# A change to a kernel

A Trainium2 kernel in Tile. Each change is traced through the code before it is run; then its result is given, and at the end why.

## The inputs

From the reference program:

~~~python
D_MODEL = 1024
BATCH = 1
SEQ = 256
DEPTH = 1
ML_HEADS = 4
ML_DQK = 128
ML_DV = 256
CONV_K = 4
RET_HEADS = 4
RET_DQK = 128
RET_DV = 256
ROPE_BASE = 10000.0
CHUNK = 128
N_EXPERTS = 32
TOP_K = 4
D_EXPERT = D_MODEL
SWIGLU_LIMIT = 7.0
SWIGLU_ALPHA = 1.702
EXPERT_BLOCK = 256
EPS = 1e-5
ML_QK_W = ML_HEADS * ML_DQK
ML_V_W = ML_HEADS * ML_DV
RET_QK_W = RET_HEADS * RET_DQK
RET_V_W = RET_HEADS * RET_DV
IN_SIZES = (2 * ML_QK_W, ML_V_W, ML_V_W, 2 * ML_HEADS, RET_QK_W, RET_QK_W, RET_V_W, RET_V_W, D_MODEL, D_MODEL)
D_IN = sum(IN_SIZES)
kernel_name = "hybrid_mlstm_retention_moe_adaln"
_drawn_inputs = setup_inputs
def setup_inputs(seed: int = 0) -> dict:
    key = jax.random.key(seed)
    ks = jax.random.split(key, 24)
    D, L, E, F = D_MODEL, DEPTH, N_EXPERTS, D_EXPERT
    nrm = lambda k, shape, s: jax.random.normal(k, shape, jnp.float32) * s
    x = nrm(ks[0], (BATCH, SEQ, D), 1.0)
    c = nrm(ks[1], (BATCH, D), 1.0)
    offsets = jax.random.randint(ks[2], (BATCH, 1), 0, 1024, dtype=jnp.int32)
    positions = offsets + jnp.arange(SEQ, dtype=jnp.int32)[None, :]
    b_i = -1.0 + nrm(ks[8], (L, ML_HEADS), 0.1)
    b_f = jnp.linspace(3.0, 6.0, ML_HEADS, dtype=jnp.float32)[None, :] + nrm(ks[9], (L, ML_HEADS), 0.1)
    return {
        "x": x,
        "c": c,
        "positions": positions,
        "w_ada": nrm(ks[3], (L, D, 6 * D), 0.5 * D ** -0.5),
        "b_ada": nrm(ks[4], (L, 6 * D), 0.02),
        "norm_mix_g": 1.0 + nrm(ks[5], (L, D), 0.02),
        "w_in": nrm(ks[6], (L, D, D_IN), D ** -0.5),
        "conv_w": nrm(ks[7], (L, CONV_K, 2 * ML_QK_W), CONV_K ** -0.5),
        "conv_b": nrm(ks[10], (L, 2 * ML_QK_W), 0.02),
        "b_if": jnp.concatenate([b_i, b_f], axis=-1),
        "ml_norm_g": 1.0 + nrm(ks[11], (L, ML_V_W), 0.02),
        "ret_norm_g": 1.0 + nrm(ks[12], (L, RET_V_W), 0.02),
        "w_branch_ml": nrm(ks[13], (L, ML_V_W, D), ML_V_W ** -0.5),
        "w_branch_ret": nrm(ks[14], (L, RET_V_W, D), RET_V_W ** -0.5),
        "w_out": nrm(ks[15], (L, D, D), D ** -0.5),
        "norm_ffn_g": 1.0 + nrm(ks[16], (L, D), 0.02),
        "w_router": nrm(ks[17], (L, D, E), D ** -0.5),
        "b_router": nrm(ks[18], (L, E), 0.01),
        "w_gate_up": nrm(ks[19], (L, E, D, 2 * F), D ** -0.5),
        "b_gate_up": nrm(ks[20], (L, E, 2 * F), 0.02),
        "w_down": nrm(ks[21], (L, E, F, D), F ** -0.5),
        "b_down": nrm(ks[22], (L, E, D), 0.02),
        "norm_final_g": 1.0 + nrm(ks[23], (D,), 0.02),
    }
def setup_inputs(seed=0):
    import zlib
    import numpy as np
    out = dict(_drawn_inputs(seed))
    spreads = {}
    factors = {'norm_mix_g': 7.214,
     'conv_b': 64.0,
     'ml_norm_g': 64.0,
     'ret_norm_g': 8.0,
     'norm_ffn_g': 13.699,
     'b_router': 28.898,
     'b_gate_up': 31.96,
     'b_down': 64.0,
     'norm_final_g': 8.572,
     'conv_w': 4.174}
    for name, (base, spread) in spreads.items():
        noise = np.random.default_rng([zlib.crc32(name.encode()), seed]).standard_normal(out[name].shape)
        drawn = base * np.exp(spread * noise) if base else spread * noise
        out[name] = __import__('jax').numpy.asarray(drawn.astype(out[name].dtype))
    for name, factor in factors.items():
        out[name] = (out[name] * factor).astype(out[name].dtype)
    return out
~~~

## The kernel

This version passes the check below. Parts that the changes do not touch are left out, as marked.

~~~python
import math
from contextlib import ExitStack
import numpy as np
import concourse.bass as bass
import concourse.tile as tile
from concourse import mybir
from concourse.bass import ds
from concourse._compat import with_exitstack
F32 = mybir.dt.float32
F32R = mybir.dt.float32r
BF16 = mybir.dt.bfloat16
I32 = mybir.dt.int32
U32 = mybir.dt.uint32
AF = mybir.ActivationFunctionType
OP = mybir.AluOpType
AX = mybir.AxisListType
PSUM = bass.MemoryType.PSUM
D = 1024
T = 256
H = 4
DK = 128
DV = 256
E = 32
K = 4
CAP = 64
EPS = 1e-5
QS = DK ** -0.5
BIG = 3.0e38
ALPHA = 1.702
LIMIT = 7.0
TAIL = ((0, 256), (256, 384), (384, 512))
def const_a(c):
    p = np.arange(128)
    ident = np.eye(128, dtype=np.float32)
    iota = np.broadcast_to(np.arange(1, 65, dtype=np.float32), (128, 64))
    before = (p[:, None] < p[None, :]).astype(np.float32)
    quad = ((p % 32) == 0).astype(np.float32)[:, None]
    thirds = ((p[:, None] % 32 == np.arange(32)[None]) & (p[:, None] < 96)).astype(np.float32)
    return np.ascontiguousarray(np.concatenate([ident, iota, before, quad, c[0].reshape(128, 8), thirds], axis=1))
def const_b():
    s = np.arange(128, dtype=np.float64)
    lg = np.log((1.0 - 2.0 ** (-5.0 - np.arange(H, dtype=np.float32))).astype(np.float64))
    rel = s[None, :] - s[:, None]
    causal = np.where(rel >= 0, 0.0, -1e30)
    decay = np.where(rel[:, None, :] >= 0, np.exp(lg[None, :, None] * np.maximum(rel, 0.0)[:, None, :]), 0.0) * QS
    kdec = np.exp(lg[None, :] * (127.0 - s)[:, None]) * QS
    qdec = np.broadcast_to(np.exp(lg[:, None] * (s + 1.0)[None, :])[None], (128, H, 128))
    inv = np.broadcast_to(10000.0 ** (-np.arange(64) / 64.0), (128, 64))
    parts = [causal, decay.reshape(128, -1), kdec, qdec.reshape(128, -1), inv]
    return np.ascontiguousarray(np.concatenate(parts, axis=1).astype(np.float32))
def rsqrt(nc, dst, v, t):
    nc.scalar.activation(t, v, AF.Sqrt)
    nc.vector.reciprocal(dst, t)
    nc.vector.tensor_mul(t, dst, dst)
    nc.vector.tensor_mul(t, t, v)
    nc.vector.tensor_scalar(t, t, -0.5, 1.5, op0=OP.mult, op1=OP.add)
    nc.vector.tensor_mul(dst, dst, t)
class Weight:
    def __init__(self, tiles, dim=1):
        self.tiles, self.dim = tiles, dim
    def __getitem__(self, at):
        at = list(at) + [slice(None)] * (3 - len(at))
        i = at[self.dim]
        size = (8, 512)[self.dim - 1] // 2
        n, off = divmod(i if isinstance(i, int) else i.start, size)
        at[self.dim] = off if isinstance(i, int) else slice(off, off + i.stop - i.start)
        assert isinstance(i, int) or off + i.stop - i.start <= size
        return self.tiles[n][tuple(at)]
class Pairs:
    def __init__(self, tiles):
        self.tiles = tiles
    def __getitem__(self, at):
        q, k, cs = at
        off = q * 2048 + k % 4 * 512
        return self.tiles[k // 4][:, off + cs.start:off + cs.stop]
class Pieces(Pairs):
    def __getitem__(self, at):
        q, k, cs = at
        width = cs.stop - cs.start
        assert (cs.start, cs.stop) in TAIL
        tile, off = divmod(8 * cs.start, 2048)
        step, row = divmod(k, 512 // width)
        off = (off if tile else 0) * 2 + step * 1024 + q * 512 + row * width
        return self.tiles[tile][:, off:off + width]
@with_exitstack
def block(ctx, tc, I, out, dbg=None):
    nc = tc.nc
    pe, dve, act, pool, sp = nc.tensor, nc.vector, nc.scalar, nc.gpsimd, nc.sync
    dbg = dbg or (lambda name, ap: None)
    cst = ctx.enter_context(tc.tile_pool(name="cst", bufs=1))
    bctx = ExitStack()
    big = bctx.enter_context(tc.tile_pool(name="big", bufs=1))
    def sb(pool_, shape, name, dt=F32, tag=None, bufs=None):
        return pool_.tile(shape, dt, name=name, tag=tag or name, bufs=bufs)
    def f32v(ap):
        return ap.bitcast(F32)
    NAMES = ("W0", "W1", "W2", "W3", "Z", "U3", "U5", "U6", "U1", "U2", "U4")
    ready = {f"W{i}{h}": 0 for i in range(4) for h in "ab"}
    MORE = {"U1": 4, "U2": 8, "U4": 8}
    for name in NAMES:
        for h in "ba":
            size = 2048 + (MORE.get(name, 0) if h == "a" else 0)
            big.tile([128, size], F32, name=f"first{name}{h}", tag=name + h)
    clock = [0]
    def region(tag, shape, name, dt=F32):
        return big.tile(shape, dt, name=name, tag=tag)
    def free(*tags):
        for tag in tags:
            ready[tag] = clock[0] + 0.5
    def place(tags, name, dim=1):
        clock[0] += 1
        for tag in tags:
            if tag in ready:
                ready[tag] = clock[0]
        half = [128, 4, 512] if dim == 1 else [128, 8, 256]
        return Weight([region(tag, half, name + h) for tag, h in zip(tags, "ab")], dim)
    def whole():
        return {n: max(ready[n + "a"], ready[n + "b"]) for n in NAMES if n + "a" in ready and n + "b" in ready}
    def oldest():
        free = whole()
        name = min(free, key=lambda n: (free[n], n))
        return [name + "a", name + "b"]
    def flat(t):
        return t.rearrange("p a b -> p (a b)")
    def wslot(src, name, dim=1):
        w = place(oldest(), name, dim)
        for i, t in enumerate(w.tiles):
            sp.dma_start(flat(t), src(i))
        return w
    LO, HI = slice(0, 4), slice(4, 8)
# ... lines 131 to 153 left out
    BADA, GMIX, GFFN, CW, CB, GML, GRET, GFIN = 0, 48, 56, 64, 96, 104, 112, 120
    def row_of(col8, dst, name, psum):
        for hf in range(2):
            p = psum(f"{name}{hf}")
            for q in range(4):
                k = hf * 4 + q
                pe.transpose(p[:, q * 128:(q + 1) * 128], col8[:, k:k + 1].to_broadcast([128, 128]), ident)
            act.activation(dst[:, hf * 512:(hf + 1) * 512], p, AF.Copy)
    ps = ctx.enter_context(tc.tile_pool(name="ps", bufs=2, space=PSUM))
    mm, tr, at = (lambda name, tag=tag, bufs=bufs: ps.tile([128, 512], F32, name=name, tag=tag, bufs=bufs)
                  for tag, bufs in (("mm", 4), ("tr", 2), ("at", 2)))
    def row_sum(row, z):
        p = tr(f"rs{z}")
        pe.matmul(p, ones, row[:, z * 512:(z + 1) * 512], start=True, stop=True)
        act.activation(row[:, z * 512:(z + 1) * 512], p, AF.Copy)
    def bias(p, e, n, rows=slice(0, CAP), c0=0, c1=512):
        pe.matmul(p[rows, :c1 - c0], id3[:, e:e + 1].to_broadcast([96, CAP]), bex[:, n, c0:c1], start=True, stop=False, skip_group_check=True)
    with ExitStack() as mctx:
        m2 = mctx.enter_context(tc.tile_pool(name="rout", bufs=1))
        m = mctx.enter_context(tc.tile_pool(name="mix", bufs=1))
        parts_h, parts_l = (region("Z" + h, [128, 2048], "parts" + h, F32R) for h in "ab")
        steps_ = {"h": 0, "l": 0}
        def part_of(which, shape):
            i = steps_[which] % 4 * 512
            steps_[which] += 1
            t = (parts_h if which == "h" else parts_l)[:, i:i + 512]
            return t.rearrange("p (a b) -> p a b", a=shape[1])
# ... lines 181 to 183 left out
        def t2(name):
            ring[0] += 1
            i = ring[0] % 3 * 512
            return U6b[:, i:i + 512]
        wada = {}
        def load_ada(j, tag, q):
            if j not in wada:
                wada[j] = place(["U2a", "U1b"] if j == 1 else [tag + "a", tag + "b"], f"wada{j}", 2)
            for i in range(2):
                cs = slice(i * 1024, (i + 1) * 1024)
                sp.dma_start(flat(wada[j].tiles[q])[:, cs], ada(j)(q)[:, cs])
        wfirst = [place([f"W{z}a", f"W{z}b"], f"wfirst{z}") for z in range(3)]
        def load_first(z, s):
            h, cs = s // 2, slice(s % 2 * 1024, (s % 2 + 1) * 1024)
            sp.dma_start(flat(wfirst[z].tiles[h])[:, cs], win(z)(h)[:, cs])
        sp.dma_start(ca, I["const_a"])
        U2b = region("U2b", [128, 1988], "U2b")
        hfs = [U2b[:, i * 256:(i + 1) * 256] for i in range(3)]
        cb = U2b[:, 768:1988]
        rv = cb[:, 0:128]
        sp.dma_start(rv, I["rows"])
        for t in range(2):
            sp.dma_start(x[:, t], I["x"][0, t * 128:(t + 1) * 128])
        SCALE = ((2, "U3", 0), (2, "U3", 1), (3, "W3", 0), (3, "W3", 1))
        SHIFT = ((0, "U4", 0), (0, "U4", 1), (1, "U2a", 0), (1, "U2a", 1))
# ... lines 209 to 216 left out
            if s < 3:
                load_ada(*SHIFT[s + 1])
        clock[0] = 1
        for i, z in enumerate((3, 0, 1, 2)):
            ready.update({f"W{z}a": i, f"W{z}b": i})
        csil = sb(m, [128, 8], "csil")
        crep = cb[:, 128:384].rearrange("p (k r) -> p k r", k=8)
        mod = sb(m, [128, 48], "mod")
        pool.memset(tri[:, 1], 1.0)
        def ada_cols(j, part, rhs, c0=0, n=4):
            p2 = tr(f"adac{j}{c0}")
            for q in range(n):
                pe.matmul(p2[:, q:q + 1], part[:, q * 128:(q + 1) * 128], rhs, start=True, stop=True)
            i = 4 * j + c0
            dve.tensor_add(mod[:, i:i + n], p2[:, :n], cols[:, BADA + i:BADA + i + n])
        def ada_mm(j, tag, q):
            p = tr(f"ada{j}{q}")
            for r in range(2):
                for g in range(4):
                    k = r * 4 + g
                    pe.matmul(p[g * 32:(g + 1) * 32, :256], crep[:, k], wada[j][:, k, q * 256:(q + 1) * 256],
                              start=r == 0, stop=r == 1)
            part = t2(f"part{j}{q}")
            dve.tensor_copy(part[:, :128], p[:, :128])
            act.activation(part[:, 128:256], p[:, 128:256], AF.Copy)
            return lambda: ada_cols(j, part, quad, 2 * q, 2)
        def row_seed(dst, off):
            pool.memset(dst, 0.0)
            sp.dma_start(dst[0:1], I["b_ada"][:, off:off + D])
        def ada_dve(js):
            for j in js:
                w = wslot(ada(j), f"wada{j}")
                row = {4: gm, 5: gm, 10: gf, 11: gf}.get(j)
                if row is not None:
                    part = row[:, (j % 2) * 512:(j % 2 + 1) * 512]
                else:
                    part = U6b[:, 1536:2048]
                for k in range(8):
                    if k or row is not None:
                        dve.scalar_tensor_tensor(part, w[:, k], csil[:, k:k + 1], part, op0=OP.mult, op1=OP.add)
                    else:
                        dve.tensor_scalar(part, w[:, 0], csil[:, 0:1], None, op0=OP.mult)
                    yield
                if row is None:
                    ada_cols(j, part, ones[:, 0:1])
        row_seed(gf, 5 * D)
        later = ada_dve([6, 7, 8, 9, 4, 5, 10, 11])
        def some(n):
            for _ in range(n):
                next(later, None)
        U1a = region("U1a", [128, 2052], "U1a")
        Cs = U1a[:, 0:1028].rearrange("p (h d) -> p h d", h=H)
        EX = U1a[:, 1028:2052]
        nSf = region("U2a", [128, 2056], "nS")
        nS = nSf.rearrange("p (c h d) -> p c h d", c=2, h=H)
        U1b = region("U1b", [128, 1920], "U1b")
        kw = U1b[:, 0:512].rearrange("p (h j) -> p h j", h=H)
        qi = U1b[:, 512:1024].rearrange("p (h j) -> p h j", h=H)
        SR = U1b[:, 1024:1280]
        gc = U1b[:, 1280:1536].rearrange("p (c q) -> p c q", c=2)
        cs_ = U1b[:, 1536:1664].rearrange("p (t i) -> p t i", t=2)
        sn_ = U1b[:, 1664:1920].rearrange("p (t s i) -> p t s i", t=2, s=2)
        U3a = region("U3a", [128, 2048], "U3a")
        U3b = region("U3b", [128, 2048], "U3b")
        U4a = region("U4a", [128, 2056], "U4a")
        vE = U4a.rearrange("p (c h d) -> p c h d", c=2, h=H)
        rvv = region("U4b", [128, 2, D], "rvv")
        hH, hL = (region("U5" + h, [128, 8, T], "h" + h, F32R) for h in "ab")
        def split_high(w, name):
            wh = part_of("h", w.shape)
            act.activation(wh, w, AF.Copy)
            return w, wh, name
        def split_low(w, wh, name):
            wl = part_of("l", w.shape)
            dve.tensor_sub(wl, w, f32v(wh))
            return wh, wl
        def split(w, name):
            return split_low(*split_high(w, name))
        def products1(o, k, part, a, i=0):
            wh, wl = part
            for t in range(2):
                tk = slice(t * 128, (t + 1) * 128)
                pe.matmul(o[t], a[0][:, k, tk], wh[:, i], start=k == 0, stop=False)
                pe.matmul(o[t], a[0][:, k, tk], wl[:, i], start=False, stop=False)
                pe.matmul(o[t], a[1][:, k, tk], wh[:, i], start=False, stop=k == 7)
        def products(o, w, name, a, row=None, cs=slice(0, 512)):
            n = cs.stop - cs.start
            per = 512 // n
            for q in range(0, 8, per):
                wq = w[:, q:q + per, cs]
                if row is not None:
                    dve.tensor_tensor(wq, wq, row.rearrange("p (o n) -> p o n", o=1).to_broadcast([128, per, n]), op=OP.mult)
                part = split(wq, f"{name}q{q}")
                for i in range(per):
                    products1(o, q + i, part, a, i)
        def proj1(src, name, a):
            w = wslot(src, name)
            o = [mm(f"{name}_p{t}") for t in range(2)]
            products(o, w, name, a)
            return o
        def productsT(o, k, part):
            wh, wl = part
            for b in range(4):
                dst = o[b // 2][:, (b % 2) * 256:(b % 2 + 1) * 256]
                cs = slice(b * 128, (b + 1) * 128)
                st = k == 0 and b % 2 == 0
                pe.matmul(dst, wh[:, 0, cs], hH[:, k], start=st, stop=False, skip_group_check=True)
                pe.matmul(dst, wl[:, 0, cs], hH[:, k], start=False, stop=False, skip_group_check=True)
                pe.matmul(dst, wh[:, 0, cs], hL[:, k], start=False, stop=k == 7, skip_group_check=True)
        hh = (hH, hL)
        qT, kT = (U3a[:, z * 1024:(z + 1) * 1024].rearrange("p (h j) -> p h j", h=H) for z in range(2))
        r1 = sb(m, [128, 3, 2], "r1")
        xn = y
        msc = sb(m, [128, 8], "msc")
        xnT = U1a[:, 0:8 * T].rearrange("p (k j) -> p k j", k=8)
        wq0, wq1, wv0 = wfirst
        def scale(s):
            ks = slice(2 * s, 2 * s + 2)
            dve.scalar_tensor_tensor(msc[:, ks], mod[:, 8 + 2 * s:10 + 2 * s], 1.0,
                                     cols[:, GMIX + 2 * s:GMIX + 2 * s + 2], op0=OP.add, op1=OP.mult)
        def modulated(k):
            hf = hfs[k % 3]
            dve.tensor_scalar(hf, xnT[:, k], msc[:, k:k + 1], mod[:, k:k + 1], op0=OP.mult, op1=OP.add)
            act.activation(hH[:, k], xnT[:, k], AF.Identity, bias=mod[:, k:k + 1], scale=msc[:, k:k + 1])
            dve.tensor_sub(hL[:, k], hf, f32v(hH[:, k]))
        pool.memset(vE[:, :, :, DV:DV + 1], 1.0)
        wif = sb(m, [128, 8, 8], "wif")
        sp.dma_start(flat(wif), I["wif"])
        bif = sb(m, [128, 1], "bif")
        for q in range(2):
            sp.dma_start(bif[q * 32:q * 32 + 4], I["b_if"][0, q * 4:q * 4 + 4].rearrange("(a o) -> a o", o=1))
        post = sb(m, [128, 2], "post", I32)
        sp.dma_start(post, I["positions"][0].rearrange("(t p) -> p t", p=128))
        causal = cb[:, 0:128]
        decay = cb[:, 128:640]
        kdec = cb[:, 640:644]
        qdec = cb[:, 644:1156]
        inv = cb[:, 1156:1220]
        wifs = sb(m, [128, 2, 416], "wifs", F32R, tag="gm")
        pool.memset(f32v(wifs), 0.0)
        EX4 = EX.rearrange("p (c h j) -> p c h j", c=2, h=H)
        EX2 = EX.rearrange("p (c hj) -> p c hj", c=2)
        G = nSf[:, 0:6 * T].rearrange("p (i j) -> p i j", i=6)
        rqk = [U3b[:, z * 1024:(z + 1) * 1024].rearrange("p (t h j) -> p t h j", t=2, h=H) for z in range(2)]
        held = {}
        def advance(steps, n=1):
            for _ in range(n if steps else 0):
                next(steps, None)
        def chain_of(*gens):
            for g in gens:
                yield from g
        def both(*gens):
            gens = list(gens)
            while gens:
                gens = [g for g in gens if next(g, 0) is None]
                yield
        def slow(gen):
            for _ in gen:
                yield
                yield
        def conv(z):
            cv = {}
            def taps(b):
                o = oqk[z]
                src = o[b // 2][:, (b % 2) * 256:(b % 2 + 1) * 256]
                return z * 4 + b, src, lambda j: cols[:, CW + j * 8 + z * 4 + b:CW + j * 8 + z * 4 + b + 1]
            for b in range(6):
                if b < 4:
                    c8, src, tap = taps(b)
                    cv[b] = hfs[c8 % 3]
                    act.activation(cv[b], src, AF.Identity, bias=cols[:, CB + c8:CB + c8 + 1], scale=tap(3))
                if b > 1:
                    act.activation((qT, kT)[z][:, b - 2], cv[b - 2], AF.Silu)
                if 0 < b < 5:
                    c8, src, tap = taps(b - 1)
                    for j in range(3):
                        d = 3 - j
                        dve.scalar_tensor_tensor(cv[b - 1][:, d:], src[:, :T - d], tap(j), cv[b - 1][:, d:], op0=OP.mult, op1=OP.add)
                    yield
        def gate_weights():
            step = lambda part, q: wifs[:, part, q * 32:q * 32 + 288].rearrange("p (k c) -> p k c", c=36)[:, :, 0:4]
            for q in range(2):
                s = slice(q * 4, q * 4 + 4)
                act.activation(step(0, q), wif[:, :, s], AF.Copy)
                dve.tensor_sub(step(1, q), wif[:, :, s], f32v(step(0, q)))
        def gate_products():
            fi = held["fi"] = tr("fi")
            for k in range(8):
                wifh, wifl = (wifs[:, i, 36 * k:36 * k + 128] for i in range(2))
                pe.matmul(fi[:, :T], wifh, hH[:, k], start=k == 0, stop=False)
                pe.matmul(fi[:, :T], wifl, hH[:, k], start=False, stop=False)
                pe.matmul(fi[:, :T], wifh, hL[:, k], start=False, stop=k == 7)
        def tables():
            posf = sb(m, [128, 2], "posf")
            dve.tensor_copy(posf, post)
            ang = t2("ang").rearrange("p (i j) -> p i j", i=4)
            for t in range(2):
                dve.tensor_scalar(ang[:, 0, t * 64:(t + 1) * 64], inv, posf[:, t:t + 1], None, op0=OP.mult)
            MAGIC = 12582912.0
            C1 = 6.28125
            C2 = float(np.float32(np.float32((2 * math.pi - C1) * 2 ** 21).astype(np.int32) / 2.0 ** 21))
            C3 = float(np.float32(2 * math.pi - C1 - C2))
            dve.tensor_scalar(ang[:, 1], ang[:, 0], 1.0 / (2 * math.pi), MAGIC, op0=OP.mult, op1=OP.add)
            dve.tensor_scalar(ang[:, 1], ang[:, 1], MAGIC, None, op0=OP.subtract)
            for cc in (C1, C2, C3):
                dve.scalar_tensor_tensor(ang[:, 0], ang[:, 1], -cc, ang[:, 0], op0=OP.mult, op1=OP.add)
            PI = 3.1415925
            dve.tensor_scalar(ang[:, 0], ang[:, 0], PI, -PI, op0=OP.min, op1=OP.max)
            two = lambda ap: ap.rearrange("p (t i) -> p t i", t=2)
            act.activation(sn_[:, :, 1], two(ang[:, 0]), AF.Sin)
            act.activation(ang[:, 2], ang[:, 0], AF.Sin, scale=0.5)
            yield
            dve.tensor_mul(ang[:, 3], ang[:, 2], ang[:, 2])
            dve.tensor_scalar(cs_, two(ang[:, 3]), -2.0, 1.0, op0=OP.mult, op1=OP.add)
            dve.tensor_scalar(sn_[:, :, 0], sn_[:, :, 1], -1.0, None, op0=OP.mult)
        def gates():
            fi = held["fi"]
            fr, hd = slice(32, 36), slice(0, 4)
            f_, u_, w_, l_, c_ = (G[fr, i] for i in range(5))
            on = G[fr, 5]
            pool.memset(on, 1.0)
            pool.memset(SR, 0.0)
            dve.tensor_scalar(f_, fi[fr, :T], bif[fr], None, op0=OP.add)
            dve.scalar_tensor_tensor(u_, f_, -1.0, f_, op0=OP.mult, op1=OP.max)
            act.activation(u_, u_, AF.Exp, scale=-1.0)
            yield
            dve.tensor_scalar(w_, u_, 1.0, None, op0=OP.add)
            act.activation(l_, w_, AF.Ln)
            dve.scalar_tensor_tensor(c_, w_, 1.0, u_, op0=OP.subtract, op1=OP.subtract, reverse1=True)
            dve.reciprocal(w_, w_)
            dve.tensor_mul(c_, c_, w_)
            yield
            dve.tensor_add(l_, l_, c_)
            dve.scalar_tensor_tensor(f_, f_, 0.0, l_, op0=OP.min, op1=OP.subtract)
            acum = U1a[0:4, 0:1024].rearrange("p (i j) -> p i j", i=4)
            a_, g_, M_, mt_ = (acum[:, i] for i in range(4))
            mp = sb(m, [4, 2], "mp")
            for c in range(2):
                cs = slice(c * 128, (c + 1) * 128)
                dve.tensor_tensor_scan(a_[:, cs], on[:, cs], f_[:, cs], initial=0.0, op0=OP.mult, op1=OP.add)
            dve.scalar_tensor_tensor(g_, fi[hd, :T], bif[hd], a_, op0=OP.add, op1=OP.subtract)
            yield
            dve.tensor_tensor_scan(M_[:, :128], g_[:, :128], g_[:, :128], initial=0.0, op0=OP.max, op1=OP.max)
            dve.tensor_add(mp[:, 0:1], a_[:, 127:128], M_[:, 127:128])
            dve.tensor_tensor_scan(M_[:, 128:], g_[:, 128:], g_[:, 128:], initial=mp[:, 0:1], op0=OP.max, op1=OP.max)
            dve.tensor_scalar(mp[:, 1:2], M_[:, 127:128], -1.0, None, op0=OP.mult)
            dve.tensor_add(mt_, a_, M_)
            dve.tensor_copy(SR[0:4], M_)
            dve.tensor_copy(SR[32:36], g_)
            act.activation(SR[64:68], mt_, AF.Exp, scale=-1.0)
            act.activation(SR[96:100, :128], g_[:, :128], AF.Exp, bias=mp[:, 1:2])
            act.activation(SR[96:100, 128:], M_[:, 128:], AF.Exp, bias=mp[:, 0:1], scale=-1.0)
        def gates_to_columns():
            gp = tr("gcp")
            for c in range(2):
                pe.transpose(gp[:, c * 128:(c + 1) * 128], SR[:, c * 128:(c + 1) * 128], ident)
            dve.tensor_copy(gc, gp[:, :256].rearrange("p (c q) -> p c q", c=2))
            yield
        def values(z, o):
            for t in range(2):
                act.activation(vE[:, t, 2 * z:2 * z + 2, :DV], o[t].rearrange("p (h d) -> p h d", h=2), AF.Copy)
        def weights_of_scores():
            for hp in range(2):
                p = at(f"Mb{hp}")
                for q in range(2):
                    h = 2 * hp + q
                    pe.matmul(p[:, q * 256:(q + 1) * 256], ident[:, h:h + 1].to_broadcast([128, 128]), SR,
                              start=True, stop=True)
                held[hp] = p
            yield
            for hp in range(2):
                for q in range(2):
                    h = 2 * hp + q
                    for c in range(2):
                        dve.scalar_tensor_tensor(EX4[:, c, h], held[hp][:, q * 256 + c * 128:q * 256 + (c + 1) * 128],
                                                 gc[:, c, 32 + h:33 + h], causal, op0=OP.subtract, op1=OP.min, reverse0=True)
                yield
            for c in range(2):
                act.activation(EX2[:, c], EX2[:, c], AF.Exp)
            p = tr("kTr")
            for h in range(H):
                pe.transpose(p[:, h * 128:(h + 1) * 128], kT[:, h, :128], ident)
            dve.tensor_tensor(kw, p.rearrange("p (h j) -> p h j", h=H),
                              gc[:, 0, 96:100].rearrange("p (h o) -> p h o", o=1).to_broadcast([128, H, 128]), op=OP.mult)
            yield
            for c in range(2):
                cs = slice(c * 128, (c + 1) * 128)
                p = at(f"S{c}")
                for h in range(H):
                    pe.matmul(p[:, h * 128:(h + 1) * 128], kT[:, h, cs], qT[:, h, cs], start=True, stop=True)
                dve.scalar_tensor_tensor(EX2[:, c], p, QS, EX2[:, c], op0=OP.mult, op1=OP.mult)
                yield
            p = at("qib")
            for h in range(H):
                pe.matmul(p[:, h * 128:(h + 1) * 128], ident[:, 96 + h:97 + h].to_broadcast([128, 128]), SR[:, 128:],
                          start=True, stop=True)
            dve.scalar_tensor_tensor(qi, p.rearrange("p (h j) -> p h j", h=H), QS, qT[:, :, 128:], op0=OP.mult, op1=OP.mult)
        def scores():
            for h in range(H):
                p = at(f"Cs{h}")
                pe.matmul(p[:, :DV + 1], kw[:, h], vE[:, 0, h], start=True, stop=True)
                act.activation(Cs[:, h], p[:, :DV + 1], AF.Copy)
                if h % 2:
                    yield
            for c in range(2):
                for h in range(H):
                    p = at(f"num{c}{h}")
                    pe.matmul(p[:, :DV + 1], EX4[:, c, h], vE[:, c, h], start=True, stop=c == 0)
                    if c:
                        pe.matmul(p[:, :DV + 1], qi[:, h], Cs[:, h], start=False, stop=True)
                    act.activation(nS[:, c, h], p[:, :DV + 1], AF.Copy)
                    if c or h % 2:
                        yield
        def rotated(z):
            for t in range(2):
                o = held[f"rqk{z}"][t]
                tt = t2(f"rt{z}{t}").rearrange("p (h s i) -> p h s i", h=H, s=2)
                ov = o.rearrange("p (h s i) -> p h s i", h=H, s=2)
                dst = rqk[z][:, t].rearrange("p h (s i) -> p (h s) i", s=2)
                dve.tensor_tensor(dst, o.rearrange("p (g i) -> p g i", i=64),
                                  cs_[:, t:t + 1].to_broadcast([128, 8, 64]), op=OP.mult)
                yield
                for s in range(2):
                    dve.tensor_tensor(tt[:, :, s], ov[:, :, 1 - s],
                                      sn_[:, t, s:s + 1].to_broadcast([128, H, 64]), op=OP.mult)
                yield
                dve.tensor_add(dst, dst, tt.rearrange("p h s i -> p (h s) i"))
                yield
        def projections():
            names = ("v1", "rqk0", "rqk1", "rv0")
            parts = {}
            for i in range(32 + 3):
                if i < 32:
                    name, k = names[i // 8], i % 8
                    parts[i] = split(held["w" + name][:, k:k + 1], f"{name}q{k}")
                i -= 3
                if i >= 0:
                    name, k = names[i // 8], i % 8
                    if k == 0:
                        held[name] = [(mm if i > 7 else at)(f"{name}_p{t}") for t in range(2)]
                    products1(held[name], k, parts.pop(i), hh)
                    if i == 7:
                        values(1, held["v1"])
                    yield i
        engines = {e.engine for e in (pe, dve, act)}
        with tc.manual_schedule(engines=engines):
# ... lines 563 to 578 left out
            def turned(k2):
                p = xp[k2] = tr(f"hT{k2}") if k2 > 1 else mm(f"hT{k2}")
                for q in range(2):
                    for t in range(2):
                        k = k2 * 2 + q
                        pe.transpose(p[:, q * 256 + t * 128:q * 256 + (t + 1) * 128], xn[:, t, k * 128:(k + 1) * 128], ident)
            def copied(k2):
                d, p = xnT[:, 2 * k2:2 * k2 + 2], xp[k2].rearrange("p (q j) -> p q j", q=2)
                if k2 % 2:
                    dve.tensor_copy(d, p)
                else:
                    act.activation(d, p, AF.Copy)
            busy = tr("busy")
            for _ in range(16):
                pe.matmul(busy[:, :128], ones, ones, start=True, stop=True)
            col = ada_mm(*SCALE[0])
            turned(0)
            copied(0)
            col()
            scale(0)
            shift = ada_mm(*SHIFT[0])
            p0 = [split(wq0[:, 0:1], "qk0q0")]
            turned(1)
            shift()
            for k in range(2):
                turned(2 + k)
                modulated(k)
                if k == 0:
                    p0.append(split(wq0[:, 1:2], "qk0q1"))
            for k in range(1, 4):
                copied(k)
            oqk = [[mm(f"qk{z}p{t}") for t in range(2)] for z in range(2)]
            ov0 = [at(f"v0_p{t}") for t in range(2)]
            for s in range(4):
                ks = (2 * s, 2 * s + 1)
                p1 = [split(wq1[:, k:k + 1], f"qk1q{k}") for k in ks]
                for k, part in zip(ks, p0):
                    productsT(oqk[0], k, part)
                if s < 3:
                    scol = ada_mm(*SCALE[s + 1])
                else:
                    act.activation(warm, csil[:, 0:1], AF.Silu)
                    gate_weights()
                    side = conv(0)
                p2 = [split(wv0[:, k:k + 1], f"v0q{k}") for k in (ks[:1] if s < 3 else ks)]
                for k, part in zip(ks, p1):
                    productsT(oqk[1], k, part)
                if s == 3:
                    advance(side, 9)
                else:
                    p2.append(split(wv0[:, ks[1]:ks[1] + 1], f"v0q{ks[1]}"))
                    scol()
                    scale(s + 1)
                    shift = ada_mm(*SHIFT[s + 1])
                products1(ov0, ks[0], p2[0], hh)
                if s < 3:
                    p0 = [split(wq0[:, k:k + 1], f"qk0q{k}") for k in (2 * s + 2, 2 * s + 3)]
                    shift()
                    for k in (2 * s + 2, 2 * s + 3):
                        modulated(k)
                products1(ov0, ks[1], p2[1], hh)
        with tc.manual_schedule(engines={pe.engine}):
            held["wv1"] = wslot(win(3), "v1")
            sp.dma_start(cb, I["const_b"])
            for z in range(2):
                held[f"wrqk{z}"] = wslot(win(6 + z), f"rqk{z}")
            held["wrv0"] = wslot(win(8), "rv0")
            gate_products()
            main = projections()
            values(0, ov0)
            side = chain_of(gates(), slow(conv(1)), tables(), gates_to_columns(), weights_of_scores(), scores())
            for i in main:
                if i == 15:
                    side = both(side, rotated(0))
                if i == 23:
                    side = both(side, rotated(1))
                if i > 0:
                    advance(side)
            advance(side, 99)
            dbg("qT", qT)
            dbg("kT", kT)
            dbg("SR", SR)
            dbg("EX", EX4)
            dbg("Cs", Cs)
            dbg("nS", nS)
        gm = sb(m, [128, D], "gm")
        row_seed(gm, 2 * D)
        def layernorm(src, name, den):
            st = sb(m, [128, 8, 6], f"st{name}", tag="st")
            mv = sb(m, [128, 8, 2], f"mv{name}", tag="mv")
            for c in range(2):
                for h in range(H):
                    dve.bn_stats(st[:, c * 4 + h], src[:, c, h, :DV])
                    dve.bn_aggr(mv[:, c * 4 + h], st[:, c * 4 + h])
            sc = sb(m, [128, 8], f"sc{name}", tag="lnsc")
            if den is not None:
                r2 = sb(m, [128, 8], f"r2{name}", tag="lnr2")
                dve.tensor_mul(r2, den, den)
                dve.tensor_mul(r2, r2, mv[:, :, 1])
                dve.tensor_scalar(sc, r2, EPS, None, op0=OP.add)
            else:
                dve.tensor_scalar(sc, mv[:, :, 1], EPS, None, op0=OP.add)
            rs = sb(m, [128, 2, 8], f"rs{name}", tag="lnrs")
            rsqrt(nc, rs[:, 0], sc, rs[:, 1])
            sc = rs[:, 0]
            if den is not None:
                dve.tensor_mul(sc, sc, den)
            for c in range(2):
                for h in range(H):
                    i = c * 4 + h
                    dve.tensor_scalar(src[:, c, h, :DV], src[:, c, h, :DV], mv[:, i, 0:1], sc[:, i:i + 1],
                                      op0=OP.subtract, op1=OP.mult)
        rq, rk = rqk
        dbg("rq", rq)
        dbg("rk", rk)
        den = sb(m, [128, 2, H], "den")
        dv = nS[:, :, :, DV]
        dve.tensor_scalar(den, dv, -1.0, None, op0=OP.mult)
        dve.tensor_tensor(den, den, dv, op=OP.max)
        dve.tensor_tensor(den, den, gc[:, :, 64:68], op=OP.max)
        den = den.rearrange("p c h -> p (c h)")
        dve.reciprocal(den, den)
        layernorm(nS, "m", den)
        brow = sb(m2, [128, E], "brow")
        sp.dma_start(brow, bass.AP(tensor=I["b_router"].tensor, offset=I["b_router"].offset, ap=[[0, 128], [1, E]]))
        wr = sb(m2, [128, 8, E], "wr")
        sp.dma_start(flat(wr), I["wr"])
        braw = [sb(m2, [rows, 512], f"braw{rows}") for rows in (128, 64)]
        sp.dma_start(braw[0], I["bgu"])
        for n in range(2):
            sp.dma_start(braw[1][n * 32:(n + 1) * 32], I["b_down"][0, :, n * 512:(n + 1) * 512])
        def expert_biases():
            dve.tensor_copy(id3, ca[:96, 329:361])
            for j, r in enumerate(braw):
                b3 = sb(m2, [r.shape[0], 3, 512], f"b3{j}", BF16)
                for i in range(3):
                    act.activation(b3[:, i], r, AF.Copy)
                    if i < 2:
                        dve.tensor_sub(r, r, b3[:, i])
                    for n in range(r.shape[0] // 32):
                        act.dma_start(bex[i * 32:(i + 1) * 32, 4 * j + n], b3[n * 32:(n + 1) * 32, i])
# ... lines 720 to 757 left out
        dbg("rS", rS)
        free("U1a", "U1b", "U2b")
        layernorm(rS, "r", None)
        def gated(src, off, func, name):
            for z in range(2):
                o = proj1(win(off + z), f"{name}{z}", hh)
                for t in range(2):
                    s = t2(f"sg{name}{z}{t}")
                    act.activation(s, o[t], func)
                    for q in range(2):
                        d = src[:, t, 2 * z + q, :DV]
                        dve.tensor_mul(d, d, s[:, q * DV:(q + 1) * DV])
                some(6)
# ... lines 771 to 846 left out
        def gate_sum(i):
            if i == 0:
                gsum[:] = [mm(f"gsum{h}") for h in range(2)]
            p = gsum[i // 2][:, i % 2 * 256:(i % 2 + 1) * 256]
            pe.matmul(p, ones, gf[:, i * 256:(i + 1) * 256], start=True, stop=True)
            act.activation(gf[:, i * 256:(i + 1) * 256], p, AF.Copy)
        for z in range(2):
            w = wslot(wb(z), f"wout{z}", dim=1 + z)
            for c0, c1 in ((0, 256), (256, 512)) if z else ((0, 512),):
# ... lines 856 to 860 left out
                if part == 2:
                    loads.enter_context(tc.manual_schedule(engines={sp.engine}))
                    chain.enter_context(tc.manual_schedule(engines={pe.engine}))
                for t in range(2):
# ... lines 865 to 910 left out
        for _ in range(5):
# ... lines 912 to 916 left out
    pairs = ctx.enter_context(tc.tile_pool(name="pairs", bufs=1, reuse_waits="tile"))
    queue = sorted(NAMES, key=lambda n: (whole()[n], n))
    def pair_tile(tag, name):
        return pairs.tile([128, 4096 + MORE.get(tag, 0)], F32, name=name, tag=tag)[:, :4096]
    for name in NAMES:
        pair_tile(name, f"pair{name}")
    def home(name):
        tag = queue.pop(0)
        queue.append(tag)
        return pair_tile(tag, name)
    s = tmp = ctx.enter_context(tc.tile_pool(name="moe", bufs=2, reuse_waits="tile"))
    yacc = None
    def weights():
        ws = sb(s, [128, 2], "ws", bufs=1)
        for t in range(2):
            act.activation(wm[:, t], lg[:, t, :E], AF.Exp, bias=negm[:, t:t + 1])
        dve.tensor_mul(wm, wm, mask)
        dve.tensor_reduce(ws, wm, axis=AX.X, op=OP.add)
        dve.reciprocal(ws, ws)
        dve.tensor_tensor(wm, wm, ws.rearrange("p (t o) -> p t o", o=1).to_broadcast([128, 2, E]), op=OP.mult)
        dbg("wm", wm)
    def blocks():
        p = at("cnt")
        pe.matmul(p[:, :E], tri[:, 1], mask[:, 0], start=True, stop=False)
        pe.matmul(p[:, :E], tri[:, 1], mask[:, 1], start=False, stop=True)
        nbf = sb(s, [1, 2, E], "nbf", bufs=1)
        dve.tensor_scalar(nbf[:, 0], p[0:1, :E], float(CAP), None, op0=OP.is_gt)
        for b in range(2, T // CAP):
            dve.tensor_scalar(nbf[:, 1], p[0:1, :E], float(b * CAP), None, op0=OP.is_gt)
            dve.tensor_add(nbf[:, 0], nbf[:, 0], nbf[:, 1])
        dve.tensor_copy(nb[:, :E], nbf[:, 0])
        dve.tensor_reduce(nbf[:, 1, 0:1], nbf[:, 0], axis=AX.X, op=OP.add)
        dve.tensor_copy(nb[:, E:E + 1], nbf[:, 1, 0:1])
    def gather(pair):
        oh = s.tile([128, 2, 2, CAP], F32, name=f"oh{pair}", tag="oh", bufs=1)
# ... lines 952 to 955 left out
        xg = s.tile([128, 8, 128], F32, name=f"xg{pair}", tag="xg", bufs=1)
# ... lines 957 to 971 left out
    def combiner(pair):
        ow = tmp.tile([128, 2, 2, CAP], F32, name=f"ow{pair}", tag="ow", bufs=1)
# ... lines 974 to 977 left out
        ohT = tmp.tile([128, T], F32R, name=f"ohT{pair}", tag="ohT", bufs=1)
        wsl = tmp.tile([128, 1], F32, name=f"wsl{pair}", tag="wsl", bufs=2)
        def turn():
            p = tr(f"cwp{pair}")
            for t in range(2):
                pe.transpose(p[:, t * 128:(t + 1) * 128], ow[:, t].rearrange("p q s -> p (q s)"), ident)
            dve.tensor_scalar(ohT, p[:, :T], 0.0, None, op0=OP.is_gt)
            dve.tensor_reduce(wsl, p[:, :T], axis=AX.X, op=OP.add)
        return ohT, wsl, turn
    def swiglu(p, a, name, r=128):
        v = p[:r].rearrange("p (z f) -> p z f", z=2)
        g = tmp.tile([128, 256], F32, name=f"g{name}", tag="swg")
        sg = tmp.tile([128, 256], F32, name=f"sg{name}", tag="sws")
        dve.tensor_scalar(g[:r], v[:, 0], LIMIT, None, op0=OP.min)
        act.activation(sg[:r], g[:r], AF.Sigmoid, scale=ALPHA)
        dve.tensor_scalar(a[:r], v[:, 1], LIMIT, -LIMIT, op0=OP.min, op1=OP.max)
        dve.scalar_tensor_tensor(a[:r], a[:r], 1.0, g[:r], op0=OP.add, op1=OP.mult)
        dve.tensor_mul(a[:r], a[:r], sg[:r])
    o = []
    def finish(base, c0, c1, src):
        if c0 == 0:
            o[:] = [s.tile([128, D], F32, name="o0", tag="xg", bufs=1), gno[:, 1]]
# ... lines 1000 to 1019 left out
        for t in range(2):
# ... lines 1021 to 1023 left out
            dve.scalar_tensor_tensor(o[t][:, c0:], x2[:, t, c0:], r, gn[:, c0:], op0=OP.mult, op1=OP.mult)
            (sp, act)[t].dma_start(out[0, t * 128:(t + 1) * 128], o[t])
    FIN = (0, 512, 768, 896)
    NP = E // 2
    def block_of(src, name, step=2048):
        tiles = [home(f"{name}{h}") for h in "ab"]
        for h in range(2):
            for c in range(0, 2048, step):
                cut = lambda ap: ap.rearrange("p (q c) -> p q c", q=2)[:, :, c:c + step] if step < 2048 else ap
                sp.dma_start(cut(tiles[h]), cut(src[h]))
        return Pairs(tiles)
    def gu(pair, n):
        return block_of(I["w1"][pair, n], f"gu{pair}{n}")
    def dn(pair, n):
        return block_of(I["w2"][pair, n], f"dn{pair}{n}", 1024 if pair == NP - 1 else 2048)
    yacc = [[mm(f"ya{t}{n}") for n in range(2)] for t in range(2)]
    waiting = []
    def fill():
        while waiting:
            waiting.pop(0)()
# ... lines 1044 to 1047 left out
    for pair in range(NP):
        last = pair == NP - 1
        def activated(n, p):
            a = tmp.tile([128, 256], F32, name=f"a{pair}{n}", tag="swa")
            swiglu(p, a, f"{pair}{n}")
            def turn(aT):
                p = tr(f"aTp{pair}{n}")
                for q in range(2):
                    pe.transpose(p[:, q * 128:(q + 1) * 128], a[:, q * 128:(q + 1) * 128], ident)
                act.activation(aT[:, 2 * n:2 * n + 2].rearrange("p k s -> p (k s)"), p[:, :256], AF.Copy)
            waiting.append(lambda: turn(aT))
        for n in range(4):
# ... lines 1060 to 1072 left out
            if n == 0:
                aT = tmp.tile([128, 8, 128], F32, name=f"aT{pair}", tag="aT", bufs=1)
# ... lines 1075 to 1084 left out
        for n in range(2):
            cuts = ((0, 512),)
            if last and n:
                cuts = TAIL
                w = Pieces([home(f"tail{h}") for h in "ab"])
                for h in range(2):
                    for c in range(0, 4096, 1024):
                        sp.dma_start(w.tiles[h][:, c:c + 1024], I["tail"][h, :, c:c + 1024])
            else:
                w = dn(pair, n)
            for c0, c1 in cuts:
# ... lines 1096 to 1107 left out
                yp = tmp.tile([128, 512], F32, name=f"yp{pair}{n}{c0}", tag=f"yp{'h' if c0 == 256 else ''}", bufs=1)[:, :c1 - c0]
                dve.scalar_tensor_tensor(yp, p[:, :c1 - c0], wsl, gf[:, cs], op0=OP.mult, op1=OP.mult)
                if last and n:
                    def ended(c0, c1, yp, ohT):
                        y2 = tr(f"y2{c0}").rearrange("p (t c) -> p t c", t=2)
                        for t in range(2):
                            pe.matmul(y2[:, t, :c1 - c0], f32v(ohT[:, t * 128:(t + 1) * 128]), yp, start=True, stop=True)
                        finish(x2, 512 + c0, 512 + c1, [y2[:, t, :c1 - c0] for t in range(2)])
                    waiting.append(lambda c0=c0, c1=c1, yp=yp, ohT=ohT: ended(c0, c1, yp, ohT))
                    continue
                parts = [tmp.tile([128, 512], F32R, name=f"yp{h}{pair}{n}", tag=f"yp{h}", bufs=1) for h in "hl"]
                act.activation(parts[0], yp, AF.Copy)
                dve.tensor_sub(parts[1], yp, f32v(parts[0]))
                def combine(pair, n, ohT, parts):
                    for t in range(2):
                        for i, part in enumerate(parts):
                            pe.matmul(yacc[t][n], ohT[:, t * 128:(t + 1) * 128], part, start=pair == i == 0,
                                      stop=i == 1 and pair >= NP - 2, skip_group_check=True)
# ... lines 1126 to 1137 left out
    with tc.If(more > 0):
        zero = s.tile([128, 128], F32, name="zero", tag="oh", bufs=1)
# ... lines 1140 to 1143 left out
        def beyond(pr, q):
            of = lambda ap: ap.rearrange("p t (r q) -> p t r q", q=2)[:, :, ds(pr, 1), q].rearrange("p t o -> p (t o)")
            one = lambda ap: ap.rearrange("p (r q) -> p r q", q=2)[:, ds(pr, 1), q]
            def load(name, n):
                w = home(f"{name}{n}{q}").rearrange("p (k c) -> p k c", k=8)
                for h in range(2):
                    src = I[{"gux": "w1", "dnx": "w2"}[name]][ds(pr, 1), n, h, :, q * 2048:(q + 1) * 2048]
                    sp.dma_start(flat(w[:, 4 * h:4 * h + 4]), src.rearrange("o p c -> (o p) c"))
                return w
            pcur = s.tile([128, 2], F32, name="pcur", tag="pcur", bufs=1)
            wcur = s.tile([128, 2], F32, name="wcur", tag="wcur", bufs=1)
            sel = s.tile([96, CAP], BF16, name="selx", tag="selx", bufs=1)
# ... lines 1156 to 1159 left out
            with tc.For_i(0, n_e, 1) as b:
                dve.tensor_scalar(pcur, pcur, float(-CAP), None, op0=OP.add)
                oh = s.tile([128, 2, CAP], F32, name="ohx", tag="oh", bufs=1)
                ow = tmp.tile([128, 2, CAP], F32, name="owx", tag="ow", bufs=1)
# ... lines 1164 to 1166 left out
                cwT = tmp.tile([CAP, T], F32, name="cwTx", tag="swa")
# ... lines 1168 to 1171 left out
                xg = s.tile([128, 8, CAP], F32, name="xgx", tag="xg", bufs=1)
# ... lines 1173 to 1180 left out
                aT = tmp.tile([128, 8, CAP], F32, name="aTx", tag="aT", bufs=1)
                for n in range(4):
# ... lines 1183 to 1187 left out
                    a = tmp.tile([128, 256], F32, name=f"ax{n}", tag="swa")
# ... lines 1189 to 1193 left out
                for n in range(2):
# ... lines 1195 to 1200 left out
                    yp = tmp.tile([CAP, 512], F32, name=f"ypx{n}", tag="yp", bufs=1)
# ... lines 1202 to 1211 left out
_INS = ["x", "positions", "b_ada", "b_if", "b_router", "b_down"]
_ROWS = ["b_ada", "norm_mix_g", "norm_ffn_g", "conv_w", "conv_b", "ml_norm_g", "ret_norm_g", "norm_final_g"]
def halves(w, dim=1, rows="kp"):
    *lead, _, cols = w.shape
    w = w.reshape(*lead, *((8, 128) if rows == "kp" else (128, 8)), cols // 512, 512)
    n = len(lead)
    k, p, b, c = (n, n + 1, n + 2, n + 3) if rows == "kp" else (n + 1, n, n + 2, n + 3)
    w = w.transpose(*range(n), b, p, k, c)
    if dim == 1:
        w = w.reshape(*lead, cols // 512, 128, 2, 2048).swapaxes(-2, -3)
    else:
        w = w.reshape(*lead, cols // 512, 128, 8, 2, 256).transpose(*range(n + 1), n + 3, n + 1, n + 2, n + 4)
    return np.ascontiguousarray(w.reshape(*lead, cols // 512, 2, 128, 2048))
def apart(a):
    return a.reshape(*a.shape[:-1], -1, 256, 2).swapaxes(-1, -2).reshape(a.shape)
def arranged(inputs):
    I = {n: np.asarray(a) for n, a in inputs.items()}
    arrays = {n: np.ascontiguousarray(I[n]) for n in _INS}
    arrays["const_a"] = const_a(I["c"])
    arrays["const_b"] = const_b()
    arrays["rows"] = np.concatenate([I[n].reshape(-1, 128) for n in _ROWS])
    win = I["w_in"][0]
# ... lines 1234 to 1258 left out
def kernel(**inputs):
# ... lines 1260 to 1263 left out
    I = {}
    feed = {}
    for n, a in arrays.items():
        feed[f"in_{n}"] = a
        I[n] = nc.dram_tensor(f"in_{n}", a.shape, mybir.dt.from_np(a.dtype), kind="ExternalInput").ap()
    o = nc.dram_tensor("out_0", (1, T, D), F32, kind="ExternalOutput").ap()
# ... lines 1270 to 1274 left out
~~~

## The check

Each version is built for the chip and then run in the instruction-level simulator with its race detector on. The run must end, and the outputs must be finite and agree with the reference within bounds. A version can fail by a data race, a semaphore race, a deadlock, NaN or inf, wrong values, a read of memory that it has not written, or a refusal by the build. The simulator fills memory that was never written with NaN and refuses most reads of bytes that still belong to an earlier tile. Tile gives a tile its slot at its first write; tiles of one tag take their slots in the order in which the code first writes them, while other ready work may be reordered; a deadlock over slots is found when the kernel is built. The race detector takes semaphore waits and drains, with what follows from them, as order. Queue order serves between TensorE's matmuls and transposes, except in the row-tile case below; on another engine it does not order a compute instruction's write after an earlier compute instruction's read, whatever the distance. It also counts as data races, when nothing orders them, two engines on one PSUM bank and 32-partition quadrant, reads included; two matmuls from different row tiles of one tiling mode into one bank and quadrant; and two Pool instructions in which different Q7 cores both read or both write the same 16 partitions, the cores being counted from each operand's start partition. A wait on an engine's compute instruction covers its earlier compute instructions. Most reads of SBUF or PSUM bytes last written under another tensor's name are refused, padding included.

## Change 1, to the kernel above

~~~diff
--- before.py
+++ after.py
@@ -351,7 +351,8 @@
         decay = cb[:, 128:640]
         kdec = cb[:, 640:644]
         qdec = cb[:, 644:1156]
-        inv = cb[:, 1156:1220]
+        inv = sb(m, [128, 64], "inv")
+        sp.dma_start(inv, I["const_b"][:, 1156:1220])
         wifs = sb(m, [128, 2, 416], "wifs", F32R, tag="gm")
         pool.memset(f32v(wifs), 0.0)
         EX4 = EX.rearrange("p (c h j) -> p c h j", c=2, h=H)
@@ -637,6 +638,9 @@
                     for k in (2 * s + 2, 2 * s + 3):
                         modulated(k)
                 products1(ov0, ks[1], p2[1], hh)
+                if s == 1:
+                    for _ in tables():
+                        pass
         with tc.manual_schedule(engines={pe.engine}):
             held["wv1"] = wslot(win(3), "v1")
             sp.dma_start(cb, I["const_b"])
@@ -646,7 +650,7 @@
             gate_products()
             main = projections()
             values(0, ov0)
-            side = chain_of(gates(), slow(conv(1)), tables(), gates_to_columns(), weights_of_scores(), scores())
+            side = chain_of(gates(), slow(conv(1)), gates_to_columns(), weights_of_scores(), scores())
             for i in main:
                 if i == 15:
                     side = both(side, rotated(0))
~~~

### Trace

1. The hunks.
   - Hunk 1: `inv` stops being columns 1156:1220 of `cb` (inside tile `U2b`). It becomes a [128, 64] F32 tile in pool `mix`, tag "inv", 256 bytes a partition, filled by its own SP DMA from `const_b`.
   - Hunk 2: at `s == 1` of the four-trip loop, inside `tc.manual_schedule(engines=engines)` with PE, DVE and ACT, `tables()` runs to its end. It touches `posf`, one `t2` slice of `U6b`, and `sn_` and `cs_`, which are views of tile `U1b`.
   - Hunk 3: `tables()` leaves the `side` chain.

2. Is the new `inv` read defined and correctly shaped? `const_b` concatenates 128 + 512 + 4 + 512 + 64 = 1220 columns, so 1156:1220 is exactly the inverse-frequency table. The DMA writes all 64 columns under the name `inv`, and `dve.tensor_scalar(ang[:, 0, ...], inv, posf[:, t:t + 1], ...)` reads the same tile. Keeping it in `cb`, filled by the load of the whole `cb`, would not have worked, since `sp.dma_start(cb, I["const_b"])` comes after the loop and `crep` occupies columns 128:384 of `cb` until then. That closes this read. The pool total cannot be formed from the printed lines; growth is 256 bytes.

3. Are the other inputs ready? `post` is loaded by `sp.dma_start(post, ...)` before the scheduled block, and `posf` is written by `dve.tensor_copy(posf, post)` before its reads. `ang` takes one 512-column slot of the three-slot ring in `U6b`. By the end of `s == 1` the callables `scol()` and `shift()` have already issued their reads of the earlier parts, so no pending part is overwritten in code order. The arithmetic operands are SBUF F32 and legal for DVE and ACT.

4. Who holds the bytes of `U1b` at that moment? `load_ada` places `wada[1]` with `place(["U2a", "U1b"] if j == 1 ...)`. Its half 0 therefore lies under tag U2a and half 1 under tag U1b, and the big pool has `bufs=1`. The new tile comes later in the code: `U1b = region("U1b", [128, 1920], "U1b")`. Its slot is given at its first write, which needs every access of `wada1b` finished.

5. When is `wada1b` last read? `SHIFT` is (0,U4,0), (0,U4,1), (1,U2a,0), (1,U2a,1). In the loop, `shift = ada_mm(*SHIFT[s + 1])`:
   - s = 0 uses SHIFT[1], which is wada0, half 1.
   - s = 1 uses SHIFT[2], which is wada1 with q = 0, the U2a half.
   - s = 2 uses SHIFT[3], which is wada1 with q = 1. `wada[j][:, k, q * 256:(q + 1) * 256]` then gives `divmod(256, 256)` = (1, 0), which is tile 1 under U1b.
   - s = 3 makes no shift.

   So `wada1b` is read by PE at s = 2.

6. What was the first write of the `U1b` tile before the change? In the printed code it was `pool.memset(SR, 0.0)` in `gates()`, after the loop and so after the s = 2 read. With the change it is `act.activation(sn_[:, :, 1], two(ang[:, 0]), AF.Sin)` at the end of s = 1. That ACT instruction must wait for the PE matmuls of SHIFT[3], which the code writes later.

7. Can PE reach those matmuls while ACT waits? ACT's order in the manual block is the code's order, and the Trainium skill's VectorE and ScalarE queues are strict FIFO (PSUM page), so nothing behind the Sin passes it. At s = 2, PE runs:
   - `productsT(oqk[0], ...)` with `p0`, whose high parts ACT wrote at s = 1 before `tables()`, so it can run.
   - `ada_mm(*SCALE[3])`, which can run.
   - `productsT(oqk[1], k, part)` with `p1`. That needs `split(wq1[:, k:k + 1], ...)`, whose first step is `act.activation(wh, w, AF.Copy)`, issued at s = 2 behind the Sin.

   `scol()` comes next and also needs ACT's half of the part. Only then does PE order reach SHIFT[3]. The ring is: ACT Sin waits for the `wada1b` release, which waits for PE SHIFT[3], which stands behind PE `productsT(oqk[1])`, which waits for the ACT copy of `wq1` k = 4, which stands behind the ACT Sin.

8. Does anything break the ring? The block pins PE, DVE and ACT together, so reordering does not move the Sin later. A second slot for the tag does not exist. The loads of `wada1` finishing early do not help, because the missing event is the read. The ring stays closed.

9. Hunk 3 otherwise: `rotated(0)` starts at i == 15, long after the loop, and would read `cs_` and `sn_` complete. The chain loses two steps, which only shifts interleaving; no fault follows from that.

10. Weighing: step 7 holds on every schedule and is met when slots are assigned during the build. The unformed space total is only a possibility. Expected is a deadlock over the U1b slot, reported at build.

Verdict before the run: it deadlocks (chance of passing: 4 in 100).

### Result

The version deadlocked.

~~~text
DeadlockException: Deadlock detected!
Tile gm_1195 (needed by I-1196, InstMemset from kernel.py::244) is waiting for a slot of tag 'gm' (without tag= or offset=, a tile's tag is its name) of pool 'mix' (bufs=1); all of that tag's slots are held by wifs_189.
Tile U1b_170 (needed by I-807, InstMemset from kernel.py::439) is waiting for a slot of tag 'U1b' (without tag= or offset=, a tile's tag is its name) of pool 'big' (bufs=1); all of that tag's slots are held by wada1b_150.
Tile rqk0b_744 (needed by I-746, InstDMACopy from kernel.py::128) is waiting for a slot of tag 'W0b' of pool 'big' (bufs=1); all of that tag's slots are held by wfirst0b_117.
Tile rqk1b_748 (needed by I-750, InstDMACopy from kernel.py::128) is waiting for a slot of tag 'W1b' of pool 'big' (bufs=1); all of that tag's slots are held by wfirst1b_119.
Tile rv0a_751 (needed by I-753, InstDMACopy from kernel.py::128) is waiting for a slot of tag 'W3a' of pool 'big' (bufs=1); all of that tag's slots are held by v1a_738.
Tile rv0b_752 (needed by I-754, InstDMACopy from kernel.py::128) is waiting for a slot of tag 'W3b' of pool 'big' (bufs=1); all of that tag's slots are held by v1b_739.
Tile wada6a_1253 (needed by I-1255, InstDMACopy from kernel.py::128) is waiting for a slot of tag 'W0a' of pool 'big' (bufs=1); all of that tag's slots are held by rqk0a_743.
Tile rv1b_1263 (needed by I-1265, InstDMACopy from kernel.py::128) is waiting for a slot of tag 'W2b' of pool 'big' (bufs=1); all of that tag's slots are held by wfirst2b_121.
Tile wada7a_1343 (needed by I-1345, InstDMACopy from kernel.py::128) is waiting for a slot of tag 'W1a' of pool 'big' (bufs=1); all of that tag's slots are held by rqk1a_747.
Tile wada8a_1614 (needed by I-1616, InstDMACopy from kernel.py::128) is waiting for a slot of tag 'W2a' of pool 'big' (bufs=1); all of that tag's slots are held by rv1a_1262.
[cut]
~~~

## Trying a fix

Steps 6 and 7 found this fault. The message's second `Tile` line gives it: U1b_170 waits for the bufs=1 slot held by wada1b_150, whose last reader, SHIFT[3], comes at s = 2. The first write to U1b must follow that reader; the other printed holders are likely downstream.

~~~diff
--- before.py
+++ after.py
@@ -639,5 +639,5 @@
                         modulated(k)
                 products1(ov0, ks[1], p2[1], hh)
-                if s == 1:
+                if s == 2:
                     for _ in tables():
                         pass
~~~

At the end of s = 2 the SHIFT[3] matmuls stand earlier in PE order and need only earlier ACT and DVE work, so the Sin can take U1b. The tables still run inside the loop, and all later readers follow. No t2 part is pending. The remaining risk is the 256 bytes of inv in a pool total that the printed lines do not give, and faults hidden by the deadlock; both weigh little. Chance of passing: 87 in 100.

The patched version passed the check.

The run confirms that moving `tables()` one trip later cures the fault, and that `inv` fits in the pool; the patched version was not run on a chip. It gives up the place at `s == 1` and keeps the rest of the change, adding no extra wait by hand. The hunk that moves `inv` was not run alone.

## Why change 1 failed

The rule is Tile's: a tile gets its slot at its first write, and with `bufs=1` that write waits for the last use of the tag's earlier tile. Inside the manual block, that use must not depend on work behind the write in the fixed order of PE, DVE and ACT.

Before the change, `tables()` ran after the loop, in the `side` chain behind `gates()`, so the s = 2 matmuls stood ahead of every printed write to the `U1b` tile.

On a chip. The build stops while the instructions are being ordered, so no program exists and nothing reaches a chip.

The trace in hindsight. Steps 4 to 8 decided it. The result names as requester the memset I-807, likely `pool.memset(SR, 0.0)`, and not the Sin of step 6. The ring through the Sin therefore rests on the code and on the patched version, which moves only the place of `tables()` and passes. The space doubt of step 2 is settled: the patched version keeps `inv`. Step 9 miscounts: `tables()` holds one `yield`, so the chain loses one step, not two; nothing rests on it.

To carry over. When a write is moved earlier into a block with fixed engine order, find the tile under each view it writes, and check that the last reader of that tag's earlier tile neither stands behind the moved write on its own engine nor waits, through any engine, for work that does.
